# A change to a kernel

A Trainium2 kernel in raw Bass. Each change is traced through the code before it is run; then its result is given, and at the end why.

## The inputs

From the reference program:

~~~python
D_MODEL = 1024
BATCH = 1
SEQ = 256
DEPTH = 2
GRID_W = 64
CTX_LEN = 256
N_MIXERS = 3
N_LAYERS_A = (DEPTH + 2) // N_MIXERS
N_LAYERS_B = (DEPTH + 1) // N_MIXERS
N_LAYERS_C = DEPTH // N_MIXERS
N_MOD = 6
HEAD_DIM = 64
N_HEADS = D_MODEL // (2 * HEAD_DIM)
V_HEAD_DIM = 2 * HEAD_DIM
Q_BLOCK = 128
ROPE_THETA = 10000.0
D_FF = 4 * D_MODEL
HYENA_EMB_DIM = 33
HYENA_FILTER_ORDER = 64
HYENA_SHORT_WIDTH = 3
HYENA_DECAY_TARGET = 1e-2
HYENA_FAST_DECAY_PCT = 0.3
HYENA_SLOW_DECAY_PCT = 1.5
CONV_WIDTH = 31
NORM_EPS = 1e-6
LN_EPS = 1e-5
DEPTH_2 = 1
MIX = D_MODEL // 2
GM_CHUNK = 128
GM_GROUPS = 4
GM_GW = MIX // GM_GROUPS
CONV_WIDTH_2 = 4
LRU_BLOCKS = 8
LRU_BW = MIX // LRU_BLOCKS
LRU_C = 8.0
N_HEADS_2 = 8
HEAD_DIM_2 = MIX // N_HEADS_2
N_KV = 2
HPG = N_HEADS_2 // N_KV
CMP_LEN = 32
CMP_STRIDE = 16
SLC_LEN = 64
SLC_TOPN = 8
WIN = 512
NSA_Q = N_HEADS_2 * HEAD_DIM_2
NSA_KV = N_KV * HEAD_DIM_2
POOL_WINDOWS = (2, 4, 8, 16)
POOL_GROUPS = len(POOL_WINDOWS)
EPS = 1e-6
def setup_inputs(seed=0):
    out = dict(first_inputs(seed))
    for name, value in second_inputs(seed + 1).items():
        if name != "x":
            out[name + "_2"] = value
    return out
def setup_inputs(seed=0):
    import zlib
    import numpy as np
    out = dict(_drawn_inputs(seed))
    spreads = {}
    factors = {'hy_b_short': 2.827,
     'hy_b_out': 29.431,
     'gm_norm_g_2': 32.541,
     'gm_b_2': 27.744,
     'lru_ba_2': 64.0,
     'lru_bx_2': 51.35,
     'cmp_pe_2': 59.614,
     'pool_scale_2': 22.033,
     'router_b_group_2': 56.104,
     'router_b_expert_2': 42.949,
     'final_norm_g_2': 8.366,
     'attn_subln': 3.244,
     'hy_b_in': 4.776,
     'conv_b_2': 6.045,
     'lru_wa_2': 3.603,
     'norm2_g_2': 8.0}
    for name, (base, spread) in spreads.items():
        noise = np.random.default_rng([zlib.crc32(name.encode()), seed]).standard_normal(out[name].shape)
        drawn = base * np.exp(spread * noise) if base else spread * noise
        out[name] = jnp.asarray(drawn.astype(out[name].dtype))
    for name, factor in factors.items():
        out[name] = (out[name] * factor).astype(out[name].dtype)
    return out
~~~

## The kernel

This version passes the check below. Parts that the changes do not touch are left out, as marked.

~~~python
from contextlib import ExitStack
import math
import numpy as np
import concourse.bass as bass
from concourse import mybir
F32 = mybir.dt.float32
F32R = mybir.dt.float32r
ACT = mybir.ActivationFunctionType
ALU = mybir.AluOpType
AX = mybir.AxisListType.X
P = 128
D = 1024
KT = D // P
T = 256
TT = T // P
DFF = 4096
HEADS = 8
# ... lines 18 to 31 left out
HD = 64
LAM_INIT = 0.8 - 0.6 * math.exp(0.0)
SCALE = HD ** -0.5
# ... lines 35 to 77 left out
    after = {w: 1 for w in range(4, 12)}
# ... lines 79 to 103 left out
def slots_of(r):
    return slice(r * P, (r + 1) * P) if r < LARGE else slice(LARGE * P + (r - LARGE) * SP, LARGE * P + (r - LARGE + 1) * SP)
# ... lines 106 to 202 left out
def program(nc, A, out):
# ... lines 204 to 206 left out
    def s(name):
        if name not in sems:
            sems[name] = stack.enter_context(nc.semaphore(name))
        return sems[name]
# ... lines 211 to 222 left out
    def cuts(tag, step):
        n = dict(turns_of[step])[tag]
        return [(c, slice(KT // n * c, KT // n * (c + 1))) for c in range(n)]
    def nth(tag, step, count):
        before = 0
# ... lines 228 to 284 left out
    with stack:
# ... lines 286 to 312 left out
        own_head = alloc(stack, "own_head", [HEADS], F32R)
        ps = stack.enter_context(nc.psum_tensor("ps", [P, 8, 512], F32))
        with ExitStack() as st:
            qbuf = alloc(st, "qbuf", [HEADS, T])
            kbuf = alloc(st, "kbuf", [HEADS, 2 * T])
# ... lines 318 to 325 left out
            obuf = alloc(st, "obuf", [HEADS, T])
            ebuf = alloc(st, "ebuf", [2, 2, 512])
            atb = alloc(st, "atb", [2, 4, T])
            diag = alloc(st, "diag", [2, 2, P])
# ... lines 330 to 352 left out
        with ExitStack() as st:
# ... lines 354 to 365 left out
            w1c = alloc(st, "w1c", [2, CMP_LEN * HD])
            w2c = alloc(st, "w2c", [2, HD])
# ... lines 368 to 434 left out
        zfeat, fw1, fw2 = y[:, 0, :], y[:, 1, 0:HD], y[:, 1, HD:3 * HD].rearrange("p (a d) -> p a d", a=2)
# ... lines 436 to 464 left out
        root_parts = [slot_out[0:HEADS, i, 0:T] for i in range(2)]
# ... lines 466 to 472 left out
        cmp_p = sq[:, 0, 0:2 * HEADS * NCMP].rearrange("p (t h n) -> p t h n", t=TT, h=HEADS)
# ... lines 474 to 527 left out
        def _(pool):
            pool.wait_ge(s("chunk_used"), I_HY)
            for dst, src in [(fwo[0:HD, :], A["hy_filt_w_out"]), (dft[:], A["dft"]), (idft[:], A["idft"])]:
# ... lines 531 to 542 left out
            for w, name in enumerate(("lru_wa", "lru_wx")):
                for o in range(2):
                    pool.dma_start(lruw[o * HD:(o + 1) * HD, w, :, o * HD:(o + 1) * HD], A[name][o]).then_inc(s("lru_loaded"), 16)
# ... lines 546 to 550 left out
        def _(pe):
# ... lines 552 to 644 left out
            def filter_layer(j):
# ... lines 646 to 648 left out
                else:
                    pe.wait_ge(s("filter_sin"), j)
                    w, x = fw2[0:HD, j - 1, :], hdn[0:HD, :]
                mm(ps[0:HD, 6, 0:T], w, x, start=True, stop=True).then_inc(s("filter_layer"), 1)
            def filter_taps(half, t0):
# ... lines 654 to 660 left out
                for d in range(2):
                    ins = mm(ps[:, b + d, :], hdn[0:HD, t0 * P:(t0 + 1) * P],
                             fwo[0:HD, d * D + half * 512:d * D + half * 512 + 512], start=True, stop=True)
# ... lines 664 to 671 left out
                ins.then_inc(s("filter_spec"), 1)
            pe.wait_ge(s("c_silu"), 1)
            def start_rows(n):
                j, c0, width = START_PIECES[n]
                pe.wait_ge(s(f"start_loaded{j // 2}"), 16)
                for k in range(KT):
                    w = k * 2 * P + c0
                    ins = mm(ps[0:2, START_BANKS[n], 0:width], csil[:, k, :], mstart[:, j, w:w + width], start=k == 0, stop=k == KT - 1)
                ins.then_inc(s("start_rows"), 1)
            def turn_rows(n):
                j, c0, width = START_PIECES[n]
                pe.wait_ge(s("start_copied"), n + 1)
                for m in range(width // P):
                    tile = 2 * j + c0 // P + m
                    ins = nc.tensor.transpose(ps[:, 7, 2 * tile:2 * tile + 2], start_row[0:2, 256 * n + m * P:256 * n + (m + 1) * P], ident[0:2, 0:2])
                return ins
            def sum_weighted(n):
                pe.wait_ge(s("start_weighted"), n + 1)
                for w in range(2):
                    for m in range(2):
                        c = 4 * START_WEIGHED[n] + 2 * m + w
                        ins = mm(ps[:, 7, c:c + 1], start_acc[:, n, w, m * P:(m + 1) * P], ones[:, 0:1], start=True, stop=True)
                return ins
            sum_squares("x", 4)
            for n in range(5):
                start_rows(n)
            for n in range(2):
                turn_rows(n)
                sum_weighted(n)
            for n in range(2, 5):
                turn_rows(n)
            sum_weighted(2).then_inc(s("mod_start"), 1)
            sum_squares("ctx", 5, src=ctx_squares)
            def sum_quarters(tag, bank):
                of_mlp = tag in ("mlp0", "mlp1")
                pe.wait_ge(s("quarters"), quarters_of(tag, 3))
                if of_mlp:
                    mm(ps[:, bank, 0:T], ones, carry[:], start=True, stop=False)
                for k in range(2):
                    mm(ps[:, bank, 0:T], ones, sq[:, k, :], start=k == 0 and not of_mlp, stop=False)
                pe.wait_ge(*nth(tag, "squares", 4))
                for k in (6, 7):
                    ins = mm(ps[:, bank, 0:T], ones, sq[:, k, :], start=False, stop=k == KT - 1)
                ins.then_inc(s("sumsq"), 1)
            lat, con_x = (uhi, ulo), (ctx_hi, ctx_lo)
            def rope(r):
                pe.wait_ge(s("qkv_drained"), r + 1)
                if r >= 2:
                    pe.wait_ge(s("rope_drained"), r - 1)
                src = qbuf[:, 2 * r:2 * r + 2, :] if r < 4 else kbuf[:, 2 * (r - 4):2 * (r - 4) + 2, T:2 * T]
                mm(ps[:, 4 + r % 2, :], rot, src, start=True, stop=True).then_inc(s("roped"), 1)
            for i, g, q in items(I_QKV, I_ATT):
                if g is None:
                    modulation(i, q)
                    continue
                b = 2 * (g % 2)
                if g >= 2:
                    pe.wait_ge(s("qkv_drained"), g - 1)
                weights_ready(i)
                if g < 4:
                    ins = tiles(i, lambda m, _: ps[:, b, m * T:(m + 1) * T], [lat]) if g else stage_first(i, b, "x")
                elif g < 8:
                    ins = tiles(i, lambda m, x_i: ps[:, b + m, (1 - x_i) * T:(2 - x_i) * T], [lat, con_x],
                                x_wait=("x", "ctx") if g == 4 else None)
                else:
                    ins = by_token(i, lambda tt: ps[:, b + tt // 2, (tt % 2) * 256:(tt % 2) * 256 + 256], [con_x, lat])
                used(ins)
                if 1 <= g <= 8:
                    rope(g - 1)
                if 7 <= g <= 9:
                    filter_layer(g - 7)
            def scores(u):
                hd, qt = divmod(u, 2)
                if u == 1:
                    pe.wait_ge(s("qkv_drained"), 12)
                if u >= 2:
                    pe.wait_ge(s("exps"), u - 1)
                for p in range(2):
                    a = slice(p * HD, (p + 1) * HD)
                    ins = mm(ps[:, 2 * (u % 2) + p, :], qbuf[a, hd, qt * P:(qt + 1) * P], kbuf[a, hd, :], start=True, stop=True)
                ins.then_inc(s("scores"), 1)
            def turn_weights(u):
                pe.wait_ge(s("att_ready"), u + 1)
                if u >= 2:
# ... lines 756 to 763 stand in the diff
                if hd:
                    pe.wait_ge(s("o_copied"), hd)
                for k in range(4):
                    ins = mm(ps[:, 6, 0:T], vbuf[:, k, hd * P:(hd + 1) * P], atb[:, hd % 2, k, :], start=k == 0, stop=k == 3)
                ins.then_inc(s("o_ready"), 1)
            pe.wait_ge(s("roped_all"), 8)
            pe.wait_ge(s("qkv_drained"), 11)
            pe.wait_ge(s("filter_arg"), 3)
            def sum_head_squares(hd):
                pe.wait_ge(s("o_squares"), hd + 1)
                pe.wait_ge(s("exps"), 16)
                return mm(ps[0:HEADS, 0, 0:T], ccol("pick")[:, 7 - hd:15 - hd], sq[:, hd, :], start=hd == 0, stop=hd == 7)
            def spread_head_roots():
                pe.wait_ge(s("o_copied"), HEADS)
                pe.wait_ge(s("mod_drained"), mods_before(I_AO) + 1)
                pe.wait_ge(s("o_rstd"), 1)
                for hd in range(HEADS):
                    o, pick = ps[:, 4 + hd // 2, (hd % 2) * T:(hd % 2 + 1) * T], own_head[0:HEADS, hd:hd + 1].to_broadcast([HEADS, P])
                    mm(o, pick, root_parts[0], start=True, stop=False)
                    ins = mm(o, pick, root_parts[1], start=False, stop=True)
                    if hd % 2:
                        ins.then_inc(s("o_spread"), 1)
            for u in range(2 * HEADS + 4):
                if u < 2 * HEADS:
                    scores(u)
                if 2 <= u <= 2 * HEADS + 1:
                    turn_weights(u - 2)
                if u == 2 * HEADS + 1:
                    for hd in range(6):
                        sum_head_squares(hd)
                if u >= 5 and u % 2:
                    values((u - 5) // 2)
                if u % 2 == 0 and u < 2 * HEADS:
                    modulation(I_ATT + u // 2, MODS.index(I_ATT + u // 2))
            sum_head_squares(6)
            sum_head_squares(7).then_inc(s("o_sumsq"), 1)
            idle_work(3, 5)
            spread_head_roots()
            def head_parts(step):
                def wait(k):
                    if k % 2 == 0:
                        pe.wait_ge(s(step), k // 2 + 1)
                return wait
            def out_rows(tag, i0, first):
                for g in range(4):
                    weights_ready(i0 + g)
                    used(tiles(i0 + g, lambda m, _: ps[:, g, m * T:(m + 1) * T], [(uhi, ulo)]) if g else first(i0))
                sum_quarters(tag, 4)
            out_rows("post0", I_AO, lambda i: tiles_hi_first(i, 0, uhi, ulo, head_parts("o_hi"), head_parts("o_lo")))
            idle_work(6, 6)
            def mlp(layer, tag, i0):
                sum_squares(tag + "_in", 5)
                idle_work(6, 4)
                slots, turns, rest, body = mlp_plan(layer)
                with pe.Fori(0, turns) as n:
                    for i, g, q in body:
                        if g is None:
                            modulation(i, q, n, len(body), len(body) - slots)
                            continue
                        pe.wait_ge(*mlp_nth(tag, "free", up(g + 1, n, slots)))
                        weights_ready(i, n, len(body))
                        used(tiles(i, lambda m, _: ps[:, in_bank(layer, g), m * T:(m + 1) * T], [(uhi, ulo)]) if g else stage_first(i, in_bank(layer, 0), tag + "_in"))
                for r in range(rest):
                    pe.wait_ge(*mlp_nth(tag, "free", slots * turns + r + 1))
                    weights_ready(i0 + len(body) * turns + r)
                    used(tiles(i0 + len(body) * turns + r, lambda m, _: ps[:, in_bank(layer, r), m * T:(m + 1) * T], [(uhi, ulo)]))
                for i, g, q in items(*out_span(layer)):
                    if g is None:
                        modulation(i, q)
                        continue
                    m0, kg = divmod(g, 4)
                    if kg == 0:
                        pe.wait_ge(*(mlp_nth(tag, "free", slots + 14 + 2 * m0) if m0 < 2 else mlp_nth(tag, "yfree", m0 - 1)))
                    if m0 == 0:
                        pe.wait_ge(*mlp_nth(tag, "hidden", slots + 4 * kg + 4))
                    weights_ready(i)
                    used(tiles(i, lambda m, _: out_banks(m0)[:, m, 0:T], [(hid_hi, hid_lo)], k0=8 * kg,
                               first=kg == 0, last=kg == 3))
                sum_quarters(tag, 4)
                idle_work(6, 7)
# ... lines 844 to 897 left out
            def compress(part):
# ... lines 899 to 902 left out
                for l in range(half * CMP_LEN // 2, (half + 1) * CMP_LEN // 2):
                    for g in range(2):
                        a = slice(g * HD, (g + 1) * HD)
                        ins = mm(ps[a, 4, 16 * c:16 * c + NCMP], w1c[a, c, l * HD:(l + 1) * HD], blocks[a, c, l, :],
# ... lines 907 to 909 left out
            def compress_out():
                pe.wait_ge(s("cmp_gelu"), 1)
                for g in range(2):
                    a = slice(g * HD, (g + 1) * HD)
                    mm(ps[a, 5, 0:NCMP], w2c[a, 0, :], hidc[a, 0, 0:NCMP], start=True, stop=True)
                    ins = mm(ps[0:NCMP, 6 + g, 0:HD], hidc[a, 1, 0:NCMP], w2c[a, 1, :], start=True, stop=True)
# ... lines 916 to 918 left out
            def nsa_scores(u):
                j, g, qt = head(u)
                a = slice(g * HD, (g + 1) * HD)
# ... lines 922 to 937 left out
            def nsa_values(u):
# ... lines 939 to 942 left out
                o = ps[g * HD:(g + 1) * HD, 4 + j % 2, qt * P:(qt + 1) * P]
                for b in range(2):
                    for k in range(qt + 1):
                        n = b * (qt + 1) + k
                        mm(o, vsw[:, k, b * P + g * HD:b * P + (g + 1) * HD], nsa_t[:, 2 * (u % 2) + n // 2, (n % 2) * P:(n % 2 + 1) * P],
                           start=n == 0, stop=False)
                mm(o, vc[0:NCMP, g * HD:(g + 1) * HD], cmp_t[:, qt * 8 + g * 4 + j, :], start=False, stop=True).then_inc(s("nsa_out"), 1)
            sum_squares("mix_in", 5)
            idle_work(6, 8)
            for g in range(16):
# ... lines 953 to 958 left out
                elif g == 5:
                    sl = i % RING
                    for k in range(KT):
                        a = slice(k * 256, k * 256 + 24)
# ... lines 963 to 974 left out
            def beside(t):
# ... lines 976 to 997 left out
                if t == 6:
                    pe.wait_ge(s("gm_ready"), 1)
                    pe.wait_ge(s("rec_tanh"), 2)
                    for qt in range(2):
                        for g in range(2):
                            a = slice(g * HD, (g + 1) * HD)
# ... lines 1004 to 1151 left out
            def rank_tokens():
                pe.wait_ge(*routed("act", "places_copied"))
                pe.wait_ge(*routed("dve", "experts_known"))
                for t0 in range(TT):
                    a = slice(t0 * P, (t0 + 1) * P)
# ... lines 1157 to 1364 left out
        def _(act):
# ... lines 1366 to 1394 left out
                else:
                    fn(std[:], ps[:, bank, 0:T], ACT.Sqrt, bias=eps, scale=1.0 / D).then_inc(s("std"), 1)
            def high(tag, src, dst, shift=None):
                for c, part in cuts(tag, "hi"):
                    act.wait_ge(*nth(tag, "normed", c + 1))
                    if shift is None:
                        ins = fn(dst[:, part, :], src[:, part, :], ACT.Copy)
                    else:
                        for k in range(part.start, part.stop):
                            ins = fn(dst[:, k, :], src[:, k, :], ACT.Identity, bias=shift[:, k:k + 1])
                    ins.then_inc(s("hi"), 1)
            def next_squares(tag, prev, dst=sq):
                if tag in CARRIED:
                    act.wait_ge(*nth(prev, "std", 1))
                    fn(carry_of(tag), std[:], ACT.Square, scale=math.sqrt(EPS * D / P))
                for c, part in cuts(tag, "squares"):
                    act.wait_ge(*nth(prev, "h", c + 1))
                    fn(dst[:, part, :], h[:, part, :], ACT.Square).then_inc(s("squares"), 1)
            act.wait_ge(s("small_loaded"), 16 * 4)
            fn(csil[:], cvec[:], ACT.Tanh, scale=0.5).then_inc(s("c_tanh"), 1)
            fn(zero[:], eps, ACT.Copy, scale=0.0)
            act.wait_ge(s("x_loaded"), 16)
            act.wait_ge(s("lam_sums"), 1)
            fn(own_head[0:HEADS, :], ident[0:HEADS, 0:HEADS], ACT.Copy)
            def copy_rows(n):
                act.wait_ge(s("start_rows"), n + 1)
                width = START_PIECES[n][2]
                fn(start_row[0:2, 256 * n:256 * n + width], ps[0:2, START_BANKS[n], 0:width], ACT.Copy).then_inc(s("start_copied"), 1)
            squares("x", h)
            root("x", 4)
            for n in range(4):
                copy_rows(n)
            split(0)
            copy_rows(4)
            act.wait_ge(s("ctx_loaded"), 16)
            act.wait_ge(s("start_weighted"), 3)
            squares("ctx", ctx, ctx_squares)
            high("x", y, uhi, mod_scale(0, 0, 0))
            act.wait_ge(*nth("ctx", "sumsq", 1))
            fn(hdn[:], ps[:, 5, 0:T], ACT.Sqrt, bias=eps, scale=1.0 / D).then_inc(s("std"), 1)
            for i in range(1, RING):
                split(i)
            def filter_sin(j):
                act.wait_ge(s("filter_arg"), j + 1)
                fn(hdn[0:HD, :], farg[0:HD, :], ACT.Sin).then_inc(s("filter_sin"), 1)
            act.wait_ge(*nth("x", "lo", 4))
            for dst, src in [(zfeat[0:33, :], A["zfeat"]), (fw1[0:33, :], A["hy_filt_w1"]), (fw2[0:HD], A["hy_filt_w2"]),
                             (fpar[0:HD, :], A["fpar"])]:
                act.dma_start(dst, src).then_inc(s("filter_loaded"), 16)
            for i, g, q in items(I_QKV, I_ATT):
                if g is None:
                    split(i + RING)
                    continue
                b = 2 * (g % 2)
                product(i)
                if g < 4:
                    ins = fn(qbuf[:, 2 * g:2 * g + 2, :], ps[:, b, :].rearrange("p (m t) -> p m t", m=2), ACT.Copy)
                elif g < 8:
                    ins = fn(kbuf[:, 2 * (g - 4):2 * (g - 4) + 2, :], ps[:, b:b + 2, :], ACT.Copy)
                else:
                    v0 = (g - 8) * 256
                    ins = fn(vbuf[:, :, v0:v0 + 256], ps[:, b:b + 2, :].rearrange("p b (t c) -> p (b t) c", t=2), ACT.Copy)
                ins.then_inc(s("qkv_drained"), 1)
                split(i + RING)
                if g == 0:
                    high("ctx", ctx, ctx_hi, mod_scale(0, 0, 1))
                if 7 <= g <= 9:
                    filter_sin(g - 7)
                if g == 10:
                    fn(small[:, 24:26], small[:, 22:24], ACT.Exp).then_inc(s("lam_exps"), 1)
            def exps(u):
                act.wait_ge(s("max_ready"), u + 1)
                if u >= 2:
                    act.wait_ge(s("att_turned"), u - 1)
                for p in range(2):
                    ins = fn(ebuf[:, u % 2, p, :], ps[:, 2 * (u % 2) + p, :], ACT.Exp, scale=SCALE,
                             bias=small[:, 4 * (u % 2) + p:4 * (u % 2) + p + 1],
                             accum_out=small[:, 8 + 4 * (u % 2) + p:9 + 4 * (u % 2) + p])
                ins.then_inc(s("exps"), 1)
            def head_roots():
                act.wait_ge(s("o_sumsq"), 1)
                fn(std[0:HEADS, :], ps[0:HEADS, 0, 0:T], ACT.Sqrt, bias=eps[0:HEADS, :], scale=1.0 / P).then_inc(s("o_std"), 1)
            for u in range(2 * HEADS + 4):
                if u < 2 * HEADS:
                    exps(u)
                if 2 <= u <= 2 * HEADS + 1:
                    v = u - 2
# ... lines 1482 to 1489 stand in the diff
                    root_ahead()
                if u >= 5 and u % 2:
                    hd = (u - 5) // 2
                    act.wait_ge(s("o_ready"), hd + 1)
                    fn(sq[:, hd, :], ps[:, 6, 0:T], ACT.Square).then_inc(s("o_squares"), 1)
                    fn(obuf[:, hd, :], ps[:, 6, 0:T], ACT.Copy).then_inc(s("o_copied"), 1)
            head_roots()
            for c in range(4):
                act.wait_ge(s("o_normed"), c + 1)
                fn(uhi[:, 2 * c:2 * c + 2, :], obuf[:, 2 * c:2 * c + 2, :], ACT.Copy).then_inc(s("o_hi"), 1)
            def take_rows(tag, i0, bias=None):
                for g in range(4):
                    product(i0 + g)
                    dst = slice(2 * g, 2 * g + 2)
                    if bias is None:
                        src = ps[:, g, :].rearrange("p (m t) -> p m t", m=2)
                        fn(sq[:, dst, :], src, ACT.Square).then_inc(s("squares"), 1)
                        fn(y[:, dst, :], src, ACT.Copy)
                    else:
                        for m in range(2):
                            ins = fn(sq[:, 2 * g + m, :], ps[:, g, m * T:(m + 1) * T], ACT.Square, bias=pcol(bias, 2 * g + m, 1))
                        ins.then_inc(s("squares"), 1)
                        for m in range(2):
                            fn(y[:, 2 * g + m, :], ps[:, g, m * T:(m + 1) * T], ACT.Identity, bias=pcol(bias, 2 * g + m, 1))
                    if g < 3:
                        split(i0 + g + RING)
            def root_and_split(tag, bank, first, last):
                root(tag, bank)
                for i in range(first, last):
                    split(i + RING)
            take_rows("post0", I_AO)
            root_and_split("post0", 4, I_AO + 3, I_AO + 4)
            def relu_squared(tag, g, c, n=None, step=0):
                act.wait_ge(*mlp_nth(tag, "hidden", up(c + 1, n, step)))
                r, r2 = y[:, 2 * g:2 * g + 2, :], sq[:, 2 * g:2 * g + 2, :]
                chain(fn(r, ps[:, in_bank(tag == "mlp1", g), :].rearrange("p (m t) -> p m t", m=2), ACT.Relu))
                act.sem_inc(s("mlp_free"), 1)
                dst = hid_hi[:, 2 * c:2 * c + 2, :] if n is None else hid_hi[:, bass.ds(n * (2 * step) + 2 * c, 2), :]
                chain(fn(r2, r, ACT.Square))
                fn(dst, r2, ACT.Copy).then_inc(s("mlp_hid_hi"), 1)
            def mlp(layer, tag, i0, prev):
                next_squares(tag + "_in", prev)
                root(tag + "_in", 5)
                slots, turns, rest, body = mlp_plan(layer)
                act.drain().then_inc(s("mlp_free"), slots)
                high(tag + "_in", y, uhi)
                chain(fn(carry[:], carry[:], ACT.Square))
                chain(fn(carry[:], carry[:], ACT.Square, scale=math.sqrt(EPS * D / P)))
                if layer == 0:
                    for i, c, q in items(i0, out_span(0)[0]):
                        product(i)
                        split(i + RING)
                        if c is not None:
                            relu_squared(tag, c % slots, c)
                else:
                    with act.Fori(0, turns) as n:
                        chain.enter(n, 2 * slots)
                        for i, g, q in body:
                            product(i, n, len(body))
                            split(i + RING, n, len(body))
                            relu_squared(tag, g, g, n, slots)
                    chain.leave(turns)
                for r in range(rest):
                    i = i0 + len(body) * turns + r
                    product(i)
                    split(i + RING)
                    relu_squared(tag, r, slots * turns + r)
                for i, g, q in items(out_span(layer)[0], last_out(layer) + 1):
                    if g is None:
                        split(i + RING)
                        continue
                    m0, kg = divmod(g, 4)
                    product(i)
                    if g < 15:
                        split(i + RING)
                    if kg == 3:
                        if m0 == 0:
                            act.wait_ge(*mlp_nth(tag, "hidden", slots + 16))
                        src = out_banks(m0)[:, :, 0:T]
                        fn(sq[:, 2 * m0:2 * m0 + 2, :], src, ACT.Square).then_inc(s("squares"), 1)
# ... lines 1570 to 1622 left out
            for g in range(16):
# ... lines 1624 to 1626 left out
                a = slice(2 * (g % 2), 2 * (g % 2) + 2)
# ... lines 1628 to 1653 left out
                if g == 8:
                    act.wait_ge(s("cmp_out"), 1)
                    fn(kc[:, 0:NCMP], ps[:, 5, 0:NCMP], ACT.Copy)
                    fn(vc[0:NCMP, :].rearrange("p (g d) -> p g d", g=2), ps[0:NCMP, 6:8, 0:HD], ACT.Copy).then_inc(s("cmp_stored"), 1)
# ... lines 1658 to 1864 left out
        def _(dve):
# ... lines 1866 to 1895 left out
            def modulation(i, q, n=None, step=0, turn=0):
                dve.wait_ge(s("chunk_used"), up(i + 1, n, step))
                t0 = START_TILES + 2 * q
                dst = slice(t0, t0 + 2) if n is None else bass.ds(n * (2 * turn) + t0, 2)
# ... lines 1900 to 1965 left out
            lp = rstd[:, 0:2 * HD].rearrange("p (a d) -> p a d", a=2)
# ... lines 1967 to 2005 left out
            def filter_argument(j):
# ... lines 2007 to 2010 left out
                a, r = farg[0:HD, :], frnd[0:HD, :]
# ... lines 2012 to 2014 left out
                chain(ts(a, ps[0:HD, 6, 0:T], fpar[0:HD, j:j + 1], fpar[0:HD, 3:4], ALU.add, ALU.mult))
# ... lines 2016 to 2040 left out
            def combine(u):
                dve.wait_ge(s("exps"), u + 1)
# ... lines 2043 to 2047 left out
                ts(diag[:, u % 2, 0, :], ident, r[:, 0:1], None, ALU.mult)
                ts(diag[:, u % 2, 1, :], ident, r[:, 1:2], small[:, 26:27], ALU.mult, ALU.mult).then_inc(s("att_ready"), 1)
# ... lines 2050 to 2054 left out
            for u in range(2 * HEADS + 1):
                j, odd = divmod(u, 2)
                if u < 2 * HEADS:
# ... lines 2058 to 2074 left out
            chain(nc.vector.reciprocal(rstd[0:HEADS, :], std[0:HEADS, :]))
            chain(nc.vector.tensor_copy(root_parts[0], rstd[0:HEADS, :]))
            tt(root_parts[1], rstd[0:HEADS, :], f32(root_parts[0]), ALU.subtract).then_inc(s("o_rstd"), 1)
            def normed_heads(c):
                a = slice(2 * c, 2 * c + 2)
# ... lines 2080 to 2082 left out
            def low_heads(c):
                a = slice(2 * c, 2 * c + 2)
# ... lines 2085 to 2095 left out
            def low_squared(tag, g, c, n=None, step=0):
                dve.wait_ge(*mlp_nth(tag, "hid_hi", up(c + 1, n, step)))
                r2 = sq[:, 2 * g:2 * g + 2, :]
                a = slice(2 * c, 2 * c + 2) if n is None else bass.ds(n * (2 * step) + 2 * c, 2)
# ... lines 2100 to 2140 left out
            def short_conv(g):
                first = (16, 8, 0)[g // 4] + 2 * (g % 4)
                a = slice(2 * (g % 4), 2 * (g % 4) + 2)
# ... lines 2144 to 2161 left out
            def taps_of(half, t0):
                a = slice(half * 512, half * 512 + 512)
# ... lines 2164 to 2194 left out
            for half in range(2):
                a = slice(half * 512, half * 512 + 512)
# ... lines 2197 to 2206 left out
            def low_conv(c):
                dve.wait_ge(*nth("hy", "hi", c + 1))
                a = slice(2 * c, 2 * c + 2)
                tt(ulo[:, a, :], hv[:, a, :], f32(uhi[:, a, :]), ALU.subtract).then_inc(s("lo"), 1)
            for c in range(4):
# ... lines 2212 to 2216 left out
                a = slice(2 * c, 2 * c + 2)
# ... lines 2218 to 2254 left out
            def blocks_of(c):
                src = ps[:, 0, c * T:(c + 1) * T]
                for half in range(2):
                    a = slice(16 * half, 16 * half + 16)
# ... lines 2259 to 2373 left out
            def nsa_max(u):
# ... lines 2375 to 2378 left out
                diag = sc[:, :, qt * P:(qt + 1) * P]
                chain(tt(diag, diag, over_tiles(causal, 2), ALU.add))
# ... lines 2381 to 2410 left out
            for t in range(24):
# ... lines 2412 to 2415 left out
                if g >= 4:
                    a = slice(4 * (g - 4), 4 * (g - 4) + 4)
                    dve.wait_ge(s("mg_tanh"), 4 * n + 4)
                    for half in range(2):
                        dve.wait_ge(*((s("chunk_used"), i + 1) if half else (s("br_half"), 2 * n + g - 3)))
                        b = slice(a.start + 2 * half, a.start + 2 * half + 2)
# ... lines 2422 to 2442 left out
            for g in range(4):
                dve.wait_ge(s("chunk_used"), I_WO + g + 1)
                a = slice(2 * g, 2 * g + 2)
# ... lines 2446 to 2521 left out
            def weighted(x, j):
                dve.wait_ge(s("chunk_used"), expert_at(x) + 2 + j + 1)
                dve.wait_ge(s("moe_silu"), 2 * x + j + 1)
                a = slice(2 * j, 2 * j + 2)
# ... lines 2526 to 2529 left out
            def expert_low(x, j):
                dve.wait_ge(s("moe_hi"), 2 * x + j + 1)
                a = slice(2 * j, 2 * j + 2)
                tt(elo[:, a, :], hmid[:, a, :], f32(ehi[:, a, :]), ALU.subtract).then_inc(s("moe_hid"), 1)
            def add_rows(x, j):
                dve.wait_ge(s("chunk_used"), expert_at(x) + 4 + j + 1)
                a = slice(4 * j, 4 * j + 4)
# ... lines 2537 to 2542 left out
            def gathered_low(p, c):
                dve.wait_ge(s("x_hi"), 4 * p + c + 1)
                a = slice(2 * c, 2 * c + 2)
# ... lines 2546 to 2552 left out
            for x in range(DENSE):
# ... lines 2554 to 2591 left out
                if x == 1:
                    for b in range(4):
                        dve.wait_ge(*routed("act", "inputs_hi", b))
                        a = slice((b % 2) * 512, (b % 2 + 1) * 512)
# ... lines 2596 to 2612 left out
            for r in range(LARGE):
# ... lines 2614 to 2625 left out
                for j in range(2):
# ... lines 2627 to 2630 left out
                    a = slice(512 * j, 512 * j + 512)
                    tt(slot_y[1][:, a], ps[:, 2 + j, :], f32(slot_y[0][:, a]), ALU.subtract).then_inc(s("y_lo"), 1)
                    split(c0 + 4 + j + RING)
            for r in range(LARGE, ROUTED):
# ... lines 2635 to 2648 left out
                for j in range(2):
                    dve.wait_ge(s("y_hi"), 2 * r + j + 1)
                    a = slice(512 * j, 512 * j + 512)
# ... lines 2652 to 2659 left out
def laid_out(x):
# ... lines 2661 to 2677 left out
    out = {
# ... lines 2679 to 2686 left out
        "cmp_w1": ac(a["cmp_w1_2"][0].reshape(2, 2, CMP_LEN, HD, HD).transpose(1, 3, 0, 2, 4).reshape(P, 2, CMP_LEN * HD)),
        "cmp_w2": ac(a["cmp_w2_2"][0].transpose(1, 2, 0, 3).reshape(P, 2, HD)),
# ... lines 2689 to 2691 left out
        "lru_wa": ac(a["lru_wa_2"][0].reshape(4, 2, HD, HD).transpose(1, 2, 0, 3)),
        "lru_wx": ac(a["lru_wx_2"][0].reshape(4, 2, HD, HD).transpose(1, 2, 0, 3)),
# ... lines 2694 to 2712 left out
~~~

## The check

Each version is built for the chip and then run in the instruction-level simulator with its race detector on. The run must end, and the outputs must be finite and agree with the reference within bounds. A version can fail by a data race, a semaphore race, a deadlock, NaN or inf, wrong values, a read of memory that it has not written, or a refusal by the build. The simulator fills memory that was never written with NaN and refuses most reads of bytes that still belong to an earlier tile.

## Change 1, to the kernel above

~~~diff
--- before.py
+++ after.py
@@ -756,8 +756,10 @@
                     pe.wait_ge(s("att_copied"), u - 1)
                 for k in range(4):
                     for p in range(2):
-                        ins = mm(ps[:, 4 + u % 2, k * P:(k + 1) * P], ebuf[:, u % 2, p, k * P:(k + 1) * P], diag[:, u % 2, p, :],
-                                 start=p == 0, stop=p == 1)
+                        for half in range(2):
+                            a = slice(half * HD, (half + 1) * HD)
+                            o = ps[:, 4 + half, (u % 2) * T + k * HD:(u % 2) * T + (k + 1) * HD]
+                            ins = mm(o, ebuf[a, u % 2, p, k * P:(k + 1) * P], diag[a, u % 2, p, a], start=p == 0, stop=p == 1)
                 ins.then_inc(s("att_turned"), 1)
             def values(hd):
                 pe.wait_ge(s("att_copied"), 2 * hd + 2)
@@ -1482,8 +1484,8 @@
                     act.wait_ge(s("att_turned"), v + 1)
                     if v >= 4:
                         act.wait_ge(s("o_ready"), v // 2 - 1)
-                    fn(atb[:, (v // 2) % 2, :, (v % 2) * P:(v % 2 + 1) * P], ps[:, 4 + v % 2, :].rearrange("p (k q) -> p k q", k=4),
-                       ACT.Copy).then_inc(s("att_copied"), 1)
+                    fn(atb[:, (v // 2) % 2, :, (v % 2) * P:(v % 2 + 1) * P].rearrange("p k (b q) -> p k b q", b=2),
+                       ps[:, 4:6, (v % 2) * T:(v % 2 + 1) * T].rearrange("p b (k q) -> p k b q", k=4), ACT.Copy).then_inc(s("att_copied"), 1)
                 if u % 2 == 0 and 2 * HEADS - 4 <= u <= 2 * HEADS:
                     split(I_ATT + u // 2 + 2)
                 if u == 2 * HEADS + 2:
~~~

### Trace

1. Inventory.
   - Hunk 1, `turn_weights(u)` on TensorE: each full 128-row product becomes two 64-row products. It reads `ebuf[a, u % 2, p, ...]` and `diag[a, u % 2, p, a]`. It writes bank `4 + half`, columns `(u % 2) * T + k * HD` for 64. `att_turned` is unchanged.
   - Hunk 2, the ScalarE copy for `v`: it reads `ps[:, 4:6, (v % 2) * T:...]` across both banks and writes the same `atb` region through a `k b q` view. `att_copied` is unchanged.

2. Algebra. The old product gave, for key block k, the 128x128 result ebuf^T times diag. `diag` is `ident` scaled per row, so off-diagonal 64x64 blocks are zero. Query columns 0..63 need only rows 0..63, and columns 64..127 only rows 64..127. Each half yields [128 keys, 64 queries], summed over p. The values agree.

3. Layout. For u=0, k=3, half=1: bank 5, columns 192..255. For u=1, k=0, half=0: bank 4, columns 256..319. For u=15, k=3: columns 448..511, inside the 512-column bank. The source `p b (k q) -> p k b q` splits 256 into 4x64, and the destination splits 128 into b=2, q=64. Query b*64+q lands in its old place. Both shapes are [128,4,2,64], with partitions in dim 0. Legal for ScalarE.

4. Operand legality on TensorE. `ebuf[a]` and `diag[a]` both start at partition 0 or 64, with K=64 and M=128. The output starts at partition 0 and fills one bank. `scores` already slices partitions with the same `a`, and row positions 0 and 64 are allowed starts.

5. Do two row tiles meet in one bank? The Trainium skill's PSUM page says different row tiles may not write one bank × quadrant together. Half 0 writes only bank 4 and half 1 only bank 5, so these pairs stay apart.

6. Does a start flag erase a partial sum? Per k the order is p=0 half 0, p=0 half 1, p=1 half 0, p=1 half 1. In bank 4 a start is followed by its own stop before the next k starts. Bank 5 is the same. Clearing the bits of finished columns leaves their data intact.

7. Are the same bytes reused safely? Turn u and turn u-2 share columns. `if u >= 2: pe.wait_ge(s("att_copied"), u - 1)` holds turn u until copy u-2 is done: u=2 waits for 1, u=15 waits for 14. Byte reuse is covered.

8. Does that wait also cover the banks? Before, turn u wrote bank `4 + u % 2` while copy u-1 read the other bank. Now turn u writes banks 4 and 5, and copy u-1 reads banks 4 and 5 at the other 256 columns. Copy u-1 raises `att_copied` to u, but the wait asks only for u-1. For u=1 there is no such wait at all.

9. Could another chain order copy u-1 before turn u?
   - `att_ready` needs `combine(u)`, whose printed wait is `exps` >= u+1, meaning `exps(u)` is finished. On ScalarE, iteration u issues `exps(u)` and then copy u-2; copy u-1 follows `exps(u+1)`.
   - `scores(u+2)`, just ahead of turn u, waits for `exps` >= u+1, the same point.
   - `values` in the preceding iteration (w = u+1) waits for `att_copied` = w-3 = u-2, weaker still.
   - `combine` has left-out lines 2043 to 2047, which are not guessed at.

10. Concrete trips.
   - u=1: PE may issue turn 1 once `exps` is 2 and `att_ready` is 2. ScalarE's copy 0 waits only for `att_turned` >= 1 and follows `exps(2)`.
   - u=8: turn 8 waits for `att_copied` >= 7, copy 7 waits for `att_turned` >= 8, already met by turn 7. Both may run.
   - u=15: copy 14 against turn 15, again without an order. `exps(16)` does not exist, so copy 14 follows copy 13 even sooner.
   
   In the reverse direction, copy u-1 does not wait for turn u either, since it asks for `att_turned` >= u.

11. Does disjointness of columns excuse it? The PSUM page states that a TensorE write and a ScalarE read in one bank × quadrant at once collide even on disjoint columns. Both accesses cover all four quadrants.

12. Other users: `values` uses bank 6, `scores` and `exps` banks 0 to 3. `spread_head_roots` writes banks 4 to 7 after `o_copied` >= 8, which follows all copies. No new deadlock: no wait or increment count changed.

13. Weighing. Arithmetic, shapes and flags hold. The fault is the lost bank alternation: turn u and copy u-1 share banks 4 and 5, with no printed wait between them. The likely first failure is a PSUM bank conflict at u=1 or soon after. Residual doubt lies in whether a left-out line orders them.

Verdict before the run: it fails with a data race (chance of passing: 10 in 100).

### Result

The version failed with a data race.

~~~text
PsumBankConflict: PSUM bank conflict (core 0): PE WRITE(ps) and the earlier Activation READ(ps) both use PSUM bank 4, partitions 0-31, and nothing orders them: the earlier instruction is Activation instruction #73 and engine PE is only synchronized with Activation instructions through #70.
Prior Instruction I-12076 : ACT Activation wait:S[att_turned]>=1 out=[dt.float32@atb_set:[[2048, 128], [256, 4], [1, 128]]] in=[dt.float32@ps_set+2048:[[4096, 128], [64, 4], [512, 2], [1, 64]], 0, 1, 0] func=ActivationFunctionType.Copy  update:S[att_copied]++1
Current Instruction I-2325 :  PE Matmult wait:S[att_ready]>=2 out=[dt.float32@ps_set+2304:[[4096, 128], [1, 64]]] in=[dt.float32@diag_set+256:[[512, 64], [1, 64]], dt.float32@ebuf_set+1024:[[2048, 64], [1, 128]]] start_tensor_calc=True stop_tensor_calc=False tile_size=(64, 128) tile_position=(0, 0) 
~~~

## Trying a fix

Step 8 found this: `att_turned` >= 1 and offset 2048 mark copy 0, Activation #73; `att_ready` >= 2 and offset 2304 (bank 4, column 256) mark turn 1. PE knows Activation only through #70. Turn u must wait for copy u-1, from u=1.

~~~diff
--- before.py
+++ after.py
@@ -753,6 +753,6 @@
             def turn_weights(u):
                 pe.wait_ge(s("att_ready"), u + 1)
-                if u >= 2:
-                    pe.wait_ge(s("att_copied"), u - 1)
+                if u:
+                    pe.wait_ge(s("att_copied"), u)
                 for k in range(4):
                     for p in range(2):
~~~

Turn u now follows copy u-1, and copy u follows turn u through `att_turned`, so banks 4 and 5 have one user at a time. Copy u-1 needs `exps(u+1)`, turn u-1 and values already issued by PE, so the tighter count should close no cycle. The left-out DVE and split waits are likely met too. What remains is a fault in the 64-row products that the conflict hid; their layout and flags hold. Chance of passing: 90 in 100.

The patched version passed the check.

The pass confirms that waiting for `att_copied` at u, from u=1, removes the conflict without a deadlock in the simulator; the patched version was not run on a chip. The patch cures the fault and keeps the 64-row products and the column layout. It gives up the overlap of turn u with copy u-1. The forecast guessed at the left-out DVE and `split` waits, marked as likely; the pass agrees.

## Why change 1 failed

The rule that decides the case is in the Trainium skill's PSUM page: a TensorE write and a ScalarE read are kept apart by bank × quadrant, not by bytes. Before the change, `4 + u % 2` put turn `u` and copy `u-1` in different banks, so a wait that ordered turn `u` only after copy `u-2` was enough.

On a chip the harm comes if the two accesses overlap in time: that page measures such overlap as status 1004 and mostly wrong reads, even on disjoint columns.

The trace in hindsight. The forecast before the first run was right, and by the real cause. Steps 8 and 11 decided it: the first found the wait one turn short, and the second rejected column disjointness as an excuse. The reported pair is the u=1 trip of step 10.

One phrase of step 4 is wrong by the code: the output does not fill a bank, since each product writes 64 of its 512 columns, as step 3 counts. The legality it argues for is unaffected.

Step 9 left open whether unprinted lines of `combine` order the pair; the message settles that for u=1. The failing run stopped there, so it says nothing of the trips u=8 and u=15. The patched version keeps the half-sized products, the shared banks with alternating columns and the single copy across both banks, so its pass supports steps 2, 3 and 6 and the legality that step 4 argues for in the simulator without settling row tiling on a chip.

To carry over. When a change replaces alternating PSUM banks with alternating columns in shared banks, recount each cross-engine wait per bank × quadrant: where nothing else orders the two accesses, a wait that lags two turns must lag only one, beginning with the first turn that shares a bank with an earlier copy.
